# A change to a kernel

A Trainium2 kernel in Tile. Each change is traced through the code before it is run; then its result is given, and at the end why.

## The inputs

From the reference program:

~~~python
D_MODEL = 1024
BATCH = 1
SEQ = 256
DEPTH = 2
HEAD_DIM = 64
MIX_WIDTH = D_MODEL
N_HEADS_A = (MIX_WIDTH // 2) // (2 * HEAD_DIM)
DV_A = 2 * HEAD_DIM
N_HEADS_B = (MIX_WIDTH // 2) // HEAD_DIM
DILATED_PATTERNS = ((128, 1), (512, 4), (2048, 16))
N_HEADS_C = (MIX_WIDTH // 2) // HEAD_DIM
MOBA_BLOCK = 256
MOBA_TOPK = 3
MOBA_Q_CHUNK = 16
N_HEADS_D = (MIX_WIDTH // 2) // HEAD_DIM
FORGET_BIAS_INIT = 4.0
Q_BLOCK = 128
NUM_BUCKETS = 32
MAX_DISTANCE = 128
N_BIAS_HEADS = max(N_HEADS_A + N_HEADS_B, N_HEADS_C)
D_FF = -(-8 * D_MODEL // (3 * 256)) * 256
LN_EPS = 1e-5
DEEPNORM_ALPHA = (2 * DEPTH) ** 0.25
DEEPNORM_BETA = (8 * DEPTH) ** -0.25
ATTN_SCALE = HEAD_DIM ** -0.5
AB_SIZES = [N_HEADS_A * 2 * HEAD_DIM, N_HEADS_A * 2 * HEAD_DIM, N_HEADS_A * DV_A,
            N_HEADS_B * HEAD_DIM, N_HEADS_B * HEAD_DIM, N_HEADS_B * HEAD_DIM]
CD_SIZES = [N_HEADS_C * HEAD_DIM] * 3 + [N_HEADS_D * HEAD_DIM] * 3 + [N_HEADS_D]
IN_AB = sum(AB_SIZES)
NA_KH = 8
def setup_inputs(seed=0):
    out = dict(first_inputs(seed))
    for name, value in second_inputs(seed + 1).items():
        if name != "x":
            out[name + "_2"] = value
    return out
def setup_inputs(seed=0):
    import zlib
    import numpy as np
    out = dict(_drawn_inputs(seed))
    spreads = {}
    factors = {'b_ada': 3.955,
     'diff_subln_g': 8.0,
     'forget_b': 32.056,
     'b_ada_2': 2.797,
     'norm_g_2': 8.0,
     'qk_norm_g_2': 8.0,
     'na_rpb_2': 8.0,
     'wa_sink_2': 8.0}
    for name, (base, spread) in spreads.items():
        noise = np.random.default_rng([zlib.crc32(name.encode()), seed]).standard_normal(out[name].shape)
        drawn = base * np.exp(spread * noise) if base else spread * noise
        out[name] = jnp.asarray(drawn.astype(out[name].dtype))
    for name, factor in factors.items():
        out[name] = (out[name] * factor).astype(out[name].dtype)
    return out
~~~

## The kernel

This version passes the check below. Parts that the changes do not touch are left out, as marked.

~~~python
import itertools
import math
from contextlib import ExitStack
import numpy as np
import concourse.bass as bass
import concourse.tile as tile
from concourse import mybir
F32 = mybir.dt.float32
NOSYNC = mybir.DependencyInfo(mybir.DependencyClass.NoSync, mybir.DependencyReason.DATA)
F32R = mybir.dt.float32r
BF16 = mybir.dt.bfloat16
I32 = mybir.dt.int32
AF = mybir.ActivationFunctionType
OP = mybir.AluOpType
AX = mybir.AxisListType
T = 256
WIDE = T + 2
EDGE = 8
D = 1024
KT = 8
FT = 22
ALPHA = 4.0 ** 0.25
LN_EPS = 1e-5
NORM_EPS = 1e-6
BIG = 3.0e38
MASKED = -1.0e30
def rows(ap):
    return ap.rearrange("p a (b c) -> p (a b) c", c=128)
def back(ap):
    return rows(ap)[:, :, ::-1]
class Late:
    count = 0
    def __init__(self, centred):
        Late.count += 1
        self.centred = centred
        self.scales, self.done = ("scales", Late.count), ("h", Late.count)
class Job:
    def __init__(self, th, steps, mv, common, hold=False):
        self.th, self.steps, self.mv, self.common, self.hold = th, steps, mv, common, hold
        self.key = tuple(part[0] for step in steps for part in step)
        self.s = 0 if th == "x" else 1
        self.begun = False
        self.outs, self.full, self.bank = {}, {}, None
class Block:
    def __init__(self, ctx, tc, a):
        self.tc, self.nc, self.a = tc, tc.nc, a
        ps = bass.MemoryType.PSUM
        self.const = ctx.enter_context(tc.tile_pool(name="const", bufs=1))
        self.work = ctx.enter_context(tc.tile_pool(name="work", bufs=1))
        self.psum = ctx.enter_context(tc.tile_pool(name="psum", bufs=1, space=ps))
        self.dram = ctx.enter_context(tc.tile_pool(name="dram", bufs=1, space=bass.MemoryType.DRAM))
        self.n = 0
        self.store = {}
        self.units = 0
        self.tail = False
        self.clock = 0.0
        self.threads = []
        self.open_units = 0
        self.next_start = 0.0
        self.locked = False
        self.acc = {}
        self.fences = {}
        self.fenced = 0
        self.events = set()
        self.flip = 0
        self.both = False
        self.joint = None
        self.gu = {}
        self.ones = self.const.tile([128, 1], F32, name="ones")
        self.hmem = self.const.tile([128, 2, KT, 2 * T + 2 * EDGE], F32R, name="hmem")
        self.slot = 1
    def t(self, tag, shape, dt=F32, bufs=1):
        self.n += 1
        return self.work.tile(list(shape), dt, name=f"{tag}_{self.n}", tag=tag, bufs=bufs)
    def page(self, tag="tr", shape=(128, 2, 256), dt=F32):
        return self.t(tag, shape, dt, bufs=PAGES[tag])
    def small(self, shape, dt=F32):
        return self.t("small", shape, dt, bufs=16)
    def p(self, tag, shape):
        self.n += 1
        return self.psum.tile(list(shape), F32, name=f"ps_{tag}_{self.n}", tag="ps_" + tag, bufs=BANKS[tag])
    def mm(self):
        return self.p("mm", (128, 2, 256))
    def dma(self, out, in_):
        self.nc.sync.dma_start(out, in_)
    def load_const(self, name, dt=F32):
        src = self.a[name]
        t = self.const.tile(list(src.shape), dt, name="c_" + name)
        self.dma(t, src)
        return t
    def mul(self, out, left, right, start=True, stop=True):
        self.tc.keep_in_program_order(self.nc.tensor.matmul(out, left, right, start=start, stop=stop))
        n = math.prod(right.shape[1:])
        self.clock += max(0.109, n / 2400) if right.dtype == F32R else 2 * max(0.109, n / 1200)
    def flop(self, out, in_):
        self.tc.keep_in_program_order(self.nc.tensor.transpose(out, in_, self.ident))
        self.clock += 0.109
    def lat(self, what):
        return LAT["x" if self.phase[0] == "x" else "b"][what]
    def after(self, us):
        return ("at", self.clock + us)
    def split(self, hi, lo, src, eng=None):
        return (self.nc.scalar.copy(hi, src), (eng or self.nc.vector).tensor_tensor(out=lo, in0=src, in1=hi.bitcast(F32), op=OP.subtract))
    def fence(self, ins, exempt=4):
        self.fences[ins.ins.engine] = ins.ins, exempt
        self.fenced = 0
    def behind(self, ins):
        prev, exempt = self.fences.get(ins.ins.engine, (None, 0))
        if prev is not None and self.fenced > exempt:
            self.tc.add_manual_dep(ins.ins, prev.name, NOSYNC, reason="not before a norm that others wait for")
    def weight(self, unit):
# ... lines 112 to 117 left out
        raw = self.t("raw", src.shape, bufs=RAWS)
        self.dma(raw, src)
        wh = self.t("wh", src.shape, F32R, bufs=6)
        wl = self.t("wl", src.shape, F32R, bufs=6)
        self.fenced += 1
        for ins in self.split(wh, wl, raw, self.nc.gpsimd if self.phase[0] in POOL and self.units % POOL_OF == 0 else self.nc.vector):
            self.behind(ins)
        self.store[unit] = (wh, wl, self.units)
        self.units += 1
        return wh, wl
    def feat(self, out, w, c0, h, hk, first, last, k0=0, k1=None):
        wh, wl = w
        hh, hl = h
        nk = wh.shape[1]
        for k in range(nk)[k0:k1]:
            a, b = wh[:, k, c0:c0 + 128], wl[:, k, c0:c0 + 128]
            mv, ml = hh(hk + k), hl(hk + k)
            self.mul(out, a, mv, first and k == 0, False)
            self.mul(out, b, mv, False, False)
            self.mul(out, a, ml, False, last and k == nk - 1)
    def feats(self, name, blocks, h, parts):
        ps = self.mm()
        for j, b in enumerate(blocks):
            for i, (k0, nk) in enumerate(parts):
                unit = name + (b, k0, nk)
                yield ("w", (unit,))
                self.feat(ps[:, j, :], self.weight(unit), 0, h, k0 - parts[0][0], i == 0, i == len(parts) - 1)
        return ps
    def products(self, th, name, blocks, mv, parts, common, hold=False):
        steps = [[(name + (b, k0, nk), j, 0, k0 - parts[0][0], i == 0, i == len(parts) - 1)]
                 for j, b in enumerate(blocks) for i, (k0, nk) in enumerate(parts)]
        job = Job(th, steps, mv, common, hold)
        yield ("j", job)
        return job
    def h_mv(self, k, hl, s):
        return self.hmem[:, hl, k, EDGE:EDGE + 2 * T] if s is None else self.hmem[:, hl, k, EDGE + s * T:EDGE + s * T + T]
    def piece(self, out, part, mv, s, ks):
        unit, _, c0, hk, first, last = part
        wh, wl = self.weight(unit)
        for k in ks:
            a, b = wh[:, k, c0:c0 + 128], wl[:, k, c0:c0 + 128]
            mh, ml = mv(hk + k, 0, s), mv(hk + k, 1, s)
            self.mul(out, a, mh, first and k == 0, False)
            self.mul(out, b, mh, False, False)
            self.mul(out, a, ml, False, last and k == unit[-1] - 1)
    def alone(self, job):
        if not job.begun:
            job.begun = True
            job.bank = self.mm()
        for part in job.steps.pop(0):
            job.outs[part[1]] = job.bank[:, part[1], :]
            self.piece(job.bank[:, part[1], :], part, job.mv, job.s, range(part[0][-1]))
        return not job.steps
    def together(self, jx, jc):
        parts = [part for step in jx.steps for part in step]
        todo = []
        for part in parts:
            n = part[0][-1]
            todo += [(part, range(n // 2)), (part, range(n // 2, n))]
        if jx.hold:
            a, b = parts
            n = a[0][-1]
            m = max(0, 6 - n)
            todo = [(a, range(n - 1)), (b, range(m)), (a, range(n - 1, n)), (b, range(m, n))]
        for i, (part, ks) in enumerate(todo):
            j = part[1]
            if j not in jx.full:
                jx.full[j] = jc.full[j] = bank = self.mm()
                jx.outs[j], jc.outs[j] = bank[:, 0, :], bank[:, 1, :]
            self.pace([(len(ks),)])
            self.piece(jx.full[j], part, jx.mv, None, ks)
            if i < len(todo) - 1:
                yield
    def burst(self, name, pairs, h, emit):
        banks = [self.mm() if i < 2 else self.p("s", (128, 2, 256)) for i in range(len(pairs))]
        units = [name + (p[0], 0, KT) for p in pairs]
        yield ("w", tuple(units))
        ws = [self.weight(u) for u in units]
        hh, hl = h
        for k in range(KT):
            for ps, (wh, wl) in zip(banks, ws):
                self.mul(ps[:, 0, :], wh[:, k, :], hh(k), k == 0, False)
                self.mul(ps[:, 0, :], wl[:, k, :], hh(k), False, False)
                self.mul(ps[:, 0, :], wh[:, k, :], hl(k), False, k == KT - 1)
        for i, p in enumerate(pairs):
            unit = name + (p[1], 0, KT)
            yield ("w", (unit,))
            self.feat(banks[i][:, 1, :], self.weight(unit), 0, h, 0, True, True)
            emit(i, banks[i])
    def early(self, name, pairs, late, emit):
        banks = [[self.p(t, (128, WIDE)) for _ in range(2)] for t in ("mm", "s", "o")]
        flat = [(name + (b, 0, KT), ps) for p, pair in zip(pairs, banks) for b, ps in zip(p, pair)]
        hh, hl = (self.hmem[:, i, :, late.wide] for i in range(2))
        def part(ps, w, ks):
            wh, wl = w
            for k in ks:
                self.mul(ps, wh[:, k, :], hh[:, k, :], k == 0, False)
                self.mul(ps, wl[:, k, :], hh[:, k, :], False, False)
                self.mul(ps, wh[:, k, :], hl[:, k, :], False, k == KT - 1)
        def post(i):
            t = self.page()
            cols = self.small((128, 2, 2))
            for j, ps in enumerate(banks[i]):
                self.nc.vector.tensor_copy(cols[:, j, :], ps[:, late.cols:late.cols + 2])
                self.nc.vector.tensor_tensor(out=t[:, j, :], in0=ps[:, late.rest:late.rest + T], in1=late.bc[:, 0, :],
                                             op=OP.mult)
                if late.centred is False:
                    self.nc.vector.scalar_tensor_tensor(out=t[:, j, :], in0=late.bc[:, 1, :], scalar=cols[:, j, 0:1],
                                                        in1=t[:, j, :], op0=OP.mult, op1=OP.add)
            emit(i, t, cols[:, :, 1])
# ... lines 228 to 278 left out
    def spread(self, out, col):
        self.flop(out, col.to_broadcast([128, 128]))
    def copy(self, out, in_):
        self.flip ^= 1
        if self.flip and self.both:
            self.nc.vector.tensor_copy(out, in_)
        else:
            self.nc.scalar.copy(out, in_)
    def silu_rows(self, name):
        t = self.t("cb", (128, D), bufs=2)
        self.dma(t, self.a[name].to_broadcast([128, D]))
        self.nc.scalar.activation(t, t, AF.Silu)
        return t
# ... lines 292 to 351 left out
    def ada_new(self, key):
        acc = self.const.tile([128, KT], F32, name="ada_" + "_".join(map(str, key)))
        self.store[key] = acc
        return acc
    def ada_load(self, src):
        raw = self.t("adaw", (128, D), bufs=2)
        self.dma(raw, src)
        return raw
    def ada_dot(self, acc, j, raw, v):
        with self.tc.high_priority(offset=DOT):
            ins = self.nc.vector.scalar_tensor_tensor(out=self.junk, in0=raw, scalar=1.0, in1=v, op0=OP.mult,
                                                      op1=OP.mult, accum_out=acc[:, j:j + 1], saturate=False)
        self.tc.keep_in_program_order(ins)
        self.behind(ins)
    def new_h(self, slot=None):
        if slot is None:
            slot = self.slot = 1 - self.slot
        return tuple(self.hmem[:, i, :, EDGE + slot * T:EDGE + slot * T + T] for i in range(2))
    def affine_split(self, hh, hl, src, k0, a, b):
        nc = self.nc
        h32 = self.page()
        for j in range(2):
            nc.scalar.activation(hh[:, k0 + j, :T], src[:, j, :], AF.Identity, bias=b[:, k0 + j:k0 + j + 1],
                                 scale=a[:, k0 + j:k0 + j + 1])
            nc.gpsimd.tensor_scalar(out=h32[:, j, :], in0=src[:, j, :], scalar1=a[:, k0 + j:k0 + j + 1],
                                    scalar2=b[:, k0 + j:k0 + j + 1], op0=OP.mult, op1=OP.add)
        nc.vector.tensor_tensor(out=hl[:, k0:k0 + 2, :T], in0=h32, in1=hh[:, k0:k0 + 2, :T].bitcast(F32),
                                op=OP.subtract)
    @staticmethod
    def ops(h):
        hh, hl = h
        return (lambda k: hh[:, k, :T]), (lambda k: hl[:, k, :T])
    def add_to(self, key, src, mp, eng):
        if mp == 0:
            acc = self.t("acc", (128, 256), bufs=3)
            eng.tensor_tensor(out=acc, in0=src[:, 0, :], in1=src[:, 1, :], op=OP.add)
            self.acc[key] = [acc]
        elif mp < 3:
            acc = self.acc[key][0]
            for j in range(2):
                eng.tensor_tensor(out=acc, in0=acc, in1=src[:, j, :], op=OP.add)
        else:
            self.acc[key].append(src)
    def feed(self, key, x, mp, sums=False, exempt=4):
        xs = x[:, 2 * mp:2 * mp + 2, :]
        sq = self.page()
        ins = self.nc.scalar.activation(sq, xs, AF.Square)
        if mp == 3:
            self.fence(ins, exempt)
        self.add_to((key, 1), sq, mp, self.nc.vector)
        if sums:
            self.add_to((key, 0), xs, mp, self.nc.gpsimd)
    def total(self, out, tiles):
        for i, t in enumerate(tiles):
            self.mul(out, t, self.ones, i == 0, i == len(tiles) - 1)
# ... lines 407 to 424 left out
    def ln_start(self, x):
        self.nc.vector.tensor_scalar(out=x, in0=x, scalar1=ALPHA, scalar2=None, op0=OP.mult)
# ... lines 427 to 446 left out
    def ln_late(self, g, b, sh, sc):
        nc = self.nc
        late = Late(False)
        self.n += 1
        late.a, late.b = (self.t("late", (128, KT), bufs=2) for _ in range(2))
        nc.vector.tensor_tensor(out=late.a, in0=g, in1=sc, op=OP.mult)
        nc.vector.tensor_tensor(out=late.b, in0=b, in1=sc, op=OP.mult)
        nc.vector.tensor_tensor(out=late.b, in0=late.b, in1=sh, op=OP.add)
        return late
# ... lines 456 to 505 left out
    def rms(self, th, x, a, b, late=None, covered=False):
# ... lines 507 to 539 left out
        return h
    def ffn(self, h, wi, wo, emit, gate, last_gate=None):
        nc = self.nc
        late = isinstance(h, Late)
        hf = None if late else self.ops(h)
        per = 12
        for i0 in range(0, FT, per):
            ni = min(per, FT - i0)
            gu = []
            def gated(j, ps, b=None):
# ... lines 550 to 552 left out
                sg = self.page()
                if b is None:
                    nc.scalar.activation(sg[:, 0, :], ps[:, 0, :], AF.Silu)
                    nc.vector.tensor_tensor(out=sg[:, 1, :], in0=sg[:, 0, :], in1=ps[:, 1, :], op=OP.mult)
# ... lines 557 to 560 left out
                self.split(gh[:, j % 2, :], gl[:, j % 2, :], sg[:, 1, :])
            pairs = [(2 * i, 2 * i + 1) for i in range(i0, i0 + ni)]
            n = 0
            if late and i0 == 0:
                n = 3
                yield from self.early(wi, pairs[:n], h, gated)
                hf = self.ops(h.h)
            for j in range(n, ni):
                gated(j, (yield from self.feats(wi, pairs[j], hf, ((0, KT),))))
            gf = (lambda k, gu=gu: gu[k // 2][0][:, k % 2, :]), (lambda k, gu=gu: gu[k // 2][1][:, k % 2, :])
            left = -(-(FT - i0 - ni) // per)
            yield ("need", gate if left or last_gate is None else last_gate)
            parts = [(i0 + k, min(6, ni - k)) for k in range(0, ni, 6)]
            for mp in range(4):
                blocks = (2 * mp, 2 * mp + 1)
                if late and mp < 2 and len(parts) == 1:
                    units = tuple(wo + (b,) + parts[0] for b in blocks)
                    yield ("w", units)
                    two = [self.p(tag, (128, 256)) for tag in ("mm", "s")]
                    for ks in ((0, -1), (-1, None)):
                        for u, ps in zip(units, two):
                            self.feat(ps, self.weight(u), 0, gf, 0, True, True, *ks)
                else:
                    ps = yield from self.feats(wo, blocks, gf, parts)
                    two = [ps[:, j, :] for j in range(2)]
                emit(left, mp, two)
    def ffn_pair(self, th, wi, wo, emit, gate):
        nc = self.nc
        i0 = 0
        for ni in PARTS:
            gu = [self.gu.setdefault((wi, i), []) for i in range(i0, i0 + ni)]
            def tile(i, gu=gu):
                if not gu[i]:
                    gu[i] += [self.page("g", dt=F32R), self.page("g", dt=F32R)]
                return gu[i]
            for j in range(ni):
                job = yield from self.products(th, wi, (2 * (i0 + j), 2 * (i0 + j) + 1), self.h_mv, ((0, KT),), True)
                if job.full and th == "c":
                    continue
                sg = self.page()
                gh, gl = tile(j)
                if job.full:
                    nc.scalar.activation(sg, job.full[0], AF.Silu)
                    nc.vector.tensor_tensor(out=sg, in0=sg, in1=job.full[1], op=OP.mult)
                    self.split(gh, gl, sg)
                else:
                    nc.scalar.activation(sg[:, 0, :], job.outs[0], AF.Silu)
                    nc.vector.tensor_tensor(out=sg[:, 1, :], in0=sg[:, 0, :], in1=job.outs[1], op=OP.mult)
                    self.split(gh[:, job.s, :], gl[:, job.s, :], sg[:, 1, :])
            yield ("need", gate)
            left = i0 + ni < FT
            for mp in range(4):
                if th == "x" and not left and mp == TAIL_FROM:
                    self.tail = True
                job = yield from self.products(th, wo, (2 * mp, 2 * mp + 1), lambda k, hl, s, t=tile: t(k)[hl] if s is None else t(k)[hl][:, s, :],
                                               ((i0, ni),), True, mp == 0)
                emit(left, mp, [job.outs[0], job.outs[1]])
            i0 += ni
        if th == "x":
            self.tail = False
    def add_gated(self, x, gate, mp, ps):
        for j in range(2):
            k = 2 * mp + j
            self.nc.vector.scalar_tensor_tensor(out=x[:, k, :], in0=ps[j], scalar=gate[:, k:k + 1],
                                                in1=x[:, k, :], op0=OP.mult, op1=OP.add)
    def rows_of(self, jobs):
        nc = self.nc
        total = sum(qk[0][1].shape[-1] for qk, *_ in jobs)
        s = self.p("s", (128, total))
        e = self.page("e", (128, total))
        at = 0
        for qk, *_ in jobs:
            w = qk[0][1].shape[-1]
            for i, (q, k) in enumerate(qk):
                self.mul(s[:, at:at + w], q, k, i == 0, i == len(qk) - 1)
            at += w
        at = 0
        for _, b, init, nm, _ in jobs:
            w = math.prod(b.shape[1:])
            x, y = (t[:, at:at + w] for t in (e, s))
            if len(b.shape) == 3:
                x, y = (t.rearrange("p (a b) -> p a b", b=b.shape[2]) for t in (x, y))
            nc.vector.tensor_tensor_reduce(out=x, in0=y, in1=b, scale=-1.0, scalar=BIG if init is None else init,
                                           op0=OP.add, op1=OP.min, accum_out=nm)
            at += w
        at = 0
# ... lines 647 to 651 left out
    def turn(self, e):
        nk = e.shape[-1] // 128
        pt = self.p("t", (128, nk, 128))
        for k in range(nk):
            self.flop(pt[:, k, :], e[:, k * 128:k * 128 + 128])
        out = self.page("pt", (128, nk, 128))
        self.copy(out, pt)
        return out
    def values(self, out, pt, vs):
        for i, v in enumerate(vs):
            self.mul(out, pt[:, i, :], v, i == 0, i == len(vs) - 1)
    def oturn(self, h, osb, k0, scale=None):
# ... lines 664 to 675 left out
    def normed(self, po, sm):
        nc = self.nc
        r = self.small((128, 4, 2))
        nc.vector.reciprocal(r, sm)
        osb = self.page("osb", (128, 2, 4, 64))
        for qt in range(2):
            nc.vector.tensor_tensor(out=osb[:, qt], in0=po[:, qt], in1=r[:, :, qt, None].to_broadcast([128, 4, 64]),
                                    op=OP.mult)
        return osb.rearrange("p a b c -> p a (b c)")
    def attend(self, groups, done, gate=None):
        todo = [(gi, u) for gi, (units, _) in enumerate(groups) for u in units]
        count = [len(units) for units, _ in groups]
# ... lines 688 to 728 left out
    def tables(self):
# ... lines 730 to 742 left out
        self.scratch = self.dram.tile([16, 384], F32, name="scratch")
# ... lines 744 to 746 left out
        s = self.const.tile([128, 2], F32, name="lam_s")
        nc.vector.tensor_reduce(out=s, in_=pr, axis=AX.X, op=OP.add)
        nc.scalar.activation(s, s, AF.Exp)
        self.neg_lam = self.const.tile([128, 1], F32, name="neg_lam")
# ... lines 751 to 756 left out
    def bias_tile(self, row):
        b = self.t("bias", (128, 256), bufs=3)
        sc = self.scratch
        self.dma(b, bass.AP(sc.tensor, sc.offset + row * 384, [[1, 128], [1, 256]]))
        return b
    def project(self, name, h, grp):
        nc = self.nc
        late = isinstance(h, Late)
        res = self.res[grp] = {}
        def keep(i, ps, b=None):
            kind = "qqkkvv"[i]
            sb = self.page("g")
            if b is not None:
                for j in range(2):
                    nc.vector.tensor_scalar(out=back(sb[:, j:j + 1, :]) if kind == "q" else rows(sb[:, j:j + 1, :]),
                                            in0=rows(ps[:, j:j + 1, :]), scalar1=b[:, j:j + 1],
                                            scalar2=0.125 if kind == "q" else 1.0, op0=OP.add, op1=OP.mult)
            elif kind == "q":
                nc.scalar.activation(back(sb), rows(ps), AF.Copy, scale=0.125)
            else:
                self.copy(sb, ps)
            res.setdefault(kind, []).append(sb)
        pairs = [(grp * 8 + 2 * i, grp * 8 + 2 * i + 1) for i in range(4)]
# ... lines 780 to 794 left out
    def head_ops(res, h):
        c, j, p0 = h // 4, (h % 4) // 2, 64 * (h % 2)
        return res["q"][c][p0:p0 + 64, j, :], res["k"][c][p0:p0 + 64, j, :]
    def causal_jobs(self, q, k, b, nm, sm):
        return [([(q[:, qt * 128:qt * 128 + 128], k[:, 0:qt * 128 + 128])], b[:, 0:256] if qt else b[:, b.shape[1] - 128:],
                 None, nm[:, qt:qt + 1], sm[:, qt:qt + 1]) for qt in range(2)]
    def keys(self, k, p0):
        kk = self.page("kk", (128,) + tuple(k.shape[1:]), F32R)
        here, there = kk[p0:p0 + 64], kk[64 - p0:128 - p0]
        self.nc.scalar.copy(here, k)
        self.nc.gpsimd.tensor_tensor(out=there, in0=k, in1=here.bitcast(F32), op=OP.subtract)
        return kk.rearrange("p a b -> p (a b)")
    def queries(self, q, p0):
        qq = self.page("qq", (128, 2, q.shape[1]), F32R)
        for p in (p0, 64 - p0):
            self.nc.scalar.copy(qq[p:p + 64, 0, :], q)
        self.nc.gpsimd.memset(qq[64 - p0:128 - p0, 1, :].bitcast(F32), 0.0)
        self.nc.gpsimd.tensor_tensor(out=qq[p0:p0 + 64, 1, :], in0=q, in1=qq[p0:p0 + 64, 0, :].bitcast(F32),
                                     op=OP.subtract)
        return qq[:, 0, :], qq[:, 1, :]
# ... lines 815 to 885 left out
        def finish(k, g):
            osb = self.normed(g["po"], g["sm"])
            yield self.lat("norm")
            if "o" not in box:
                box["o"] = self.new_h()
            self.oturn(box["o"], osb, k)
# ... lines 892 to 896 left out
    def forget(self, h):
        nc = self.nc
        raw = self.page(shape=(128, KT, 8))
        self.dma(raw, self.a["w_fd"])
        wh = self.const.tile([128, KT, 8], F32R, name="wfd_h")
        wl = self.const.tile([128, KT, 8], F32R, name="wfd_l")
# ... lines 903 to 911 left out
        fb = self.const.tile([128, 8], F32, name="fb")
# ... lines 913 to 933 left out
        for at, name in ((0, "cum"), (256, "cum_back")):
# ... lines 935 to 939 left out
            c = self.const.tile([128, 2, 8], F32, name=name)
# ... lines 941 to 945 left out
    def fox_bias(self, hd):
        nc = self.nc
        ps = self.p("t", (128, 384))
        for tt in range(2):
            self.spread(ps[:, tt * 128:tt * 128 + 128], self.neg_cum[:, tt, hd:hd + 1])
        b = self.t("bias", (128, 384), bufs=3)
        nc.vector.scalar_tensor_tensor(out=b[:, 0:256], in0=ps[:, 0:256], scalar=self.cum_back[:, 1, hd:hd + 1],
                                       in1=self.causal, op0=OP.add, op1=OP.add)
        nc.vector.scalar_tensor_tensor(out=b[:, 256:384], in0=ps[:, 0:128], scalar=self.cum_back[:, 0, hd:hd + 1],
                                       in1=self.causal[:, 128:256], op0=OP.add, op1=OP.add)
        return b
    def block1(self, x, cx, ct):
        nc = self.nc
        for l in range(2):
            self.phase = ("b", l)
            P = lambda g: self.store[("a1", l, g)]
# ... lines 962 to 968 left out
            def first():
                yield ("need", ("qkv", 0, l))
                yield ("need", "tables")
                yield from self.attend(self.attn_diff(box) if l == 0 else self.attn_heads(0, box, 0, self.moba_bias),
                                       ("att", 0, l))
                yield ("need", ("qkv", 1, l))
                if l == 1:
                    yield ("need", "forget")
                yield from self.attend(self.attn_heads(1, box, 4, self.dilated_bias if l == 0 else self.fox_bias),
                                       ("att", 1, l))
# ... lines 979 to 990 left out
            def emit(mp, ps):
                self.add_gated(x, P(2), mp, ps)
                self.late_tile(h, x, mp)
                self.feed("b", x, mp, True)
# ... lines 995 to 1028 left out
    def consts1(self):
        self.ident = self.load_const("ident")
        self.nc.vector.memset(self.ones, 1.0 / D)
        self.ln_g = self.load_const("ln_g")
        self.ln_b = self.load_const("ln_b")
        self.b_ada_2 = self.load_const("b_ada_2")
        self.norm_g = self.load_const("norm_g_2")
        self.causal = self.t("swap", (128, 256))
        self.dma(self.causal, self.a["causal"])
    def dilated_bias(self, hd):
        return self.bias_tile(4 + hd)
    def moba_bias(self, hd):
        return self.bias_tile(hd if hd < 4 else 8 + hd)
    def half_out(self, name, o, k0, emit):
        of = self.ops(o)
        for mp in range(4):
            unit = name + (mp, k0, 4)
            yield ("w", (unit,))
            ps = self.mm()
            w = self.weight(unit)
            for j in range(2):
                self.feat(ps[:, j, :], w, j * 128, of, k0, True, True)
            emit(mp, [ps[:, j, :] for j in range(2)])
    def consts2(self):
# ... lines 1053 to 1059 left out
        self.zeros = self.const.tile([128, 1], F32, name="zeros")
# ... lines 1061 to 1063 left out
        self.sink = self.const.tile([128, 2, 8], F32, name="sink")
        nc = self.nc
        self.dma(self.sink, self.a["wa_sink_2"].to_broadcast([128, 16]).rearrange("p (a b) -> p a b", a=2))
        self.nsink = self.const.tile([128, 2, 8], F32, name="nsink")
        nc.vector.tensor_scalar(out=self.nsink, in0=self.sink, scalar1=-1.0, scalar2=None, op0=OP.mult)
        for l in range(2):
            for i in (0, 2):
                g = self.qkg[:, l, i:i + 1]
                nc.vector.tensor_scalar(out=g, in0=g, scalar1=0.125, scalar2=None, op0=OP.mult)
    def head_norm(self, tiles, l, done, turned=None):
        nc = self.nc
        flat = [t[:, j, :] for t, *_ in tiles for j in range(t.shape[1])]
        tot = len(flat)
        v = self.small((128, 2, tot, 2))
        for i0 in range(0, tot, 4):
# ... lines 1079 to 1099 left out
        def widen():
            if len(wides) < tot:
                wides.append(self.page(shape=(128, 2, 2, 64)))
                nc.scalar.copy(wides[-1], r[:, :, len(wides) - 1, :, None].to_broadcast([128, 2, 2, 64]))
# ... lines 1104 to 1118 left out
        yield self.after(1.0)
        self.events.add(done)
    def rope(self, t, turned):
        nc = self.nc
        n = t.shape[1]
        ps = self.p("s", (128, 2, 256))
        for j in range(n):
            self.mul(ps[:, j, :], self.rot, t[:, j, :])
        tmp = self.page(shape=(128, n, 256))
        cs = [(back if turned else rows)(c[:, None, :]) for c in (self.cos, self.sin)]
        for j in range(n):
            nc.vector.tensor_tensor(out=rows(tmp[:, j:j + 1, :]), in0=rows(ps[:, j:j + 1, :]), in1=cs[1], op=OP.mult)
            nc.vector.tensor_tensor(out=rows(t[:, j:j + 1, :]), in0=rows(t[:, j:j + 1, :]), in1=cs[0], op=OP.mult)
        nc.vector.tensor_tensor(out=t, in0=t, in1=tmp, op=OP.add)
    def ffn2(self, th, x, l, s, feed, late=None):
        P = lambda g: self.store[(th, l, g)]
        g0 = 0 if s == 0 else 6
        if late is None:
            yield ("need", ("x", l, g0))
            h = yield from self.rms(th, x, P(g0 + 1), P(g0), covered=s == 0 and l == 1)
# ... lines 1139 to 1142 left out
        def emit(n_left, mp, ps):
            self.add_gated(x, P(g0 + 2), mp, ps)
            if n_left == 0 and feed:
                self.feed(th, x, mp, exempt=1)
            elif n_left == 0 and s == 1:
                self.dma(self.a["out"][:, 2 * mp:2 * mp + 2, :], x[:, 2 * mp:2 * mp + 2, :])
        w = ("w_ffn_up_2", l, s), ("w_ffn_down_2", l, s), emit, ("x", l, g0 + 2)
        yield from self.ffn_pair(th, *w) if late is None else self.ffn(h, *w)
    def out2(self, th, name, k0, emit, common):
        for mp in range(4):
            job = Job(th, [[(name + (mp, k0, 4), j, j * 128, k0, True, True) for j in range(2)]], self.h_mv, common)
            yield ("j", job)
            emit(mp, [job.outs[0], job.outs[1]])
    def kv(self, th, h, l):
        nc = self.nc
        hf = self.ops(h)
        s = 0 if th == "x" else 1
        if ("kT", l) not in self.store:
            self.store[("kT", l)] = [self.page("kT") for _ in range(5)]
        kT = self.store[("kT", l)]
        def keep(i, job, j):
            if not job.full:
                self.copy(kT[i][:, s, :], job.outs[j])
            elif th == "x":
                self.copy(kT[i], job.full[j])
        for i in range(2):
            job = yield from self.products(th, ("w_in_2", l), (8 + 2 * i, 9 + 2 * i), self.h_mv, ((0, KT),), True)
            for j in range(2):
                keep(2 * i + j, job, j)
        job = yield from self.products(th, ("w_in_2", l), (12, 13), self.h_mv, ((0, KT),), True)
        keep(4, job, 0)
        vt = self.page(shape=(128, 256))
        nc.scalar.copy(vt, job.outs[1])
        yield self.after(0.9)
        pt = self.p("t", (128, 2, 128))
        for tt in range(2):
            self.flop(pt[:, tt, :], vt[:, tt * 128:tt * 128 + 128])
        vb = self.page("g", (128, 2, 128))
        self.copy(vb, pt)
        self.spawn(self.head_norm([(kT[i][:, s:s + 1, :], 1 if i < 4 else 3, i == 4 and th == "x") for i in range(5)],
                                  l, ("k", th, l), False), HN)
        ps = yield from self.toks(("w_v_2", l), 0, hf)
        va = [self.page("g")]
        self.copy(va[0], ps)
# ... lines 1187 to 1191 left out
    def qproj(self, th, l):
        self.store[("q", th, l)] = qs = []
        for kind in range(2):
            for ci in range(2):
                job = yield from self.products(th, ("w_in_2", l), (4 * kind + 2 * ci, 4 * kind + 2 * ci + 1), self.h_mv,
                                               ((0, KT),), l == 0)
                sb = self.page("g")
                if not job.full:
                    self.copy(back(sb), rows(job.bank))
                else:
                    for j in range(2):
                        self.copy(back(sb[:, j:j + 1, :]), rows(job.outs[j][:, None, :]))
                qs.append(sb)
            self.spawn(self.head_norm([(q, 2 * kind, kind == 1 and th == "x") for q in qs[2 * kind:]], l,
                                      ("q", th, l, kind), True), HN)
        self.events.add(("free", th, l))
    def attn2(self, th, l, box, kind):
# ... lines 1209 to 1213 left out
        def make(hd):
            i, kt, kp = (hd // 2, kT[hd // 2], 64 * (hd % 2)) if kind == 0 else (hd % 4, kT[4], 64 * (hd // 4))
            bias = None
            if th == "x":
                bias = self.na_bias(l, hd) if kind == 0 else self.wmask
            if kind == 0 or hd % 4 == 0:
                kk = self.keys(kt[kp:kp + 64, 0 if th == "x" else 1:2, :], kp)
            else:
                kk = made[hd - 1][1]
            return kp, kk, self.queries(qs[i // 2][kp:kp + 64, i % 2, :], kp), bias
# ... lines 1224 to 1255 left out
        def finish(gi, g):
            sm, nm = g["sm"], g["nm"]
            if kind:
                nc.vector.tensor_tensor(out=nm, in0=nm, op=OP.add,
                                        in1=self.sink[:, l, 4 * gi:4 * gi + 4, None].to_broadcast([128, 4, 2]))
                nc.scalar.activation(nm, nm, AF.Exp)
                nc.vector.tensor_tensor(out=sm, in0=sm, in1=nm, op=OP.add)
            osb = self.normed(g["po"], sm)
            yield self.lat("norm")
            if "o" not in box:
                box["o"] = self.new_h(0 if th == "x" else 1)
            self.oturn(box["o"], osb, 4 * kind + 2 * gi)
# ... lines 1268 to 1274 left out
    def na_bias(self, l, hd):
        nc = self.nc
        b = self.t("bias", (128, 640), bufs=3)
        nc.gpsimd.memset(b[:, 384:], 0.0)
        src = self.a["rpb"]
        row = (l * 8 + hd) * 17 + 5
        self.dma(b[:, :384], bass.AP(src.tensor, src.offset + row * 64 - 48, [[1, 128], [1, 384]]))
        b6 = b[:, :384].rearrange("p (a b) -> p a b", a=6)
        nc.gpsimd.tensor_tensor(out=b6, in0=b6, in1=self.nmask[:, None, :].to_broadcast([128, 6, 64]), op=OP.add)
        return b
    def stream(self, th, x):
        for l in range(2):
            if th == "x":
                self.phase = ("x", l)
            P = lambda g: self.store[(th, l, g)]
# ... lines 1290 to 1296 left out
            def attention():
                for s in ("xc" if th == "x" else "c"):
                    yield ("need", ("k", s, l))
                    yield ("need", ("v", s, l))
                for kind in range(2):
                    yield ("need", ("q", th, l, kind))
                    yield from self.attend(self.attn2(th, l, box, kind), ("att", th, l, kind), ("free", th, l))
# ... lines 1304 to 1307 left out
            def emit(mp, ps):
                self.add_gated(x, P(5), mp, ps)
            late = None
            if l == 1:
                yield ("need", ("x", l, 6))
                late = Late(True)
                late.a, late.b = P(7), P(6)
            def emit_last(mp, ps):
                self.add_gated(x, P(5), mp, ps)
                if late is not None:
                    self.late_tile(late, x, mp)
                self.feed(th, x, mp)
            yield from self.out2(th, ("w_out_2", l), 0, emit, l == 0)
            yield ("need", ("att", th, l, 1))
            if th == "x" and l == 0:
                self.tail = True
            yield from self.out2(th, ("w_out_2", l), 4, emit_last, l == 0)
            if th == "x":
                self.tail = False
            yield from self.ffn2(th, x, l, 1, l == 0, late)
    def second(self, ct):
        nc = self.nc
        self.dma(ct, self.a["ctx_2"])
        self.consts2()
        for mp in range(4):
            self.feed("c", ct, mp)
        yield from self.stream("c", ct)
    def lead(self, xt, cx, ct):
        yield from self.block1(xt, cx, ct)
        yield from self.stream("x", xt)
    def until(self, ev):
        while ev not in self.events:
            next(self.ada, None)
    def spawn(self, gen, prio=1, name=None):
        self.threads.append({"gen": gen, "tok": ("at", 0.0), "prio": prio, "name": name})
    def step(self, t):
        tok = t["tok"] = next(t["gen"], None)
        if tok is None:
            self.threads.remove(t)
        elif tok[0] == "need" and tok[1][0] in ("a1", "x") and t["name"] == "x":
            self.until(tok[1])
    def pace(self, units):
        now, self.paced = self.paced, self.clock
        if self.calm:
            return
        self.credit += RATE[self.phase] * (sum(u[-1] for u in units) if self.phase[0] == "x" else self.clock - now)
        for _ in range(MOST):
            if self.credit >= 1:
                self.credit -= 1
                next(self.ada, None)
    def common(self, units):
        if self.phase[0] != "x":
            return units[0][0].endswith("_2")
        name, l, i = units[0][:3]
        return l == 0 or (name.startswith("w_ffn") and i == 0) or (name == "w_in_2" and i >= 8) or name == "w_v_2"
    def meet(self, behind):
        if self.tail and behind < TAIL:
            return None
        two = {t["name"]: t["tok"][1] for t in self.threads if t["name"] in ("x", "c") and t["tok"][0] == "j"}
        if len(two) < 2 or any(j.begun or not j.common for j in two.values()) or two["x"].key != two["c"].key:
            return None
        return two["x"], two["c"]
    def main(self, gen):
        self.spawn(gen, 0, "x")
        behind, limit = 0, C_FIRST
        while self.threads:
            best = None
            for t in self.threads:
                kind, *arg = t["tok"]
                prio, ready = t["prio"], self.clock
                if kind == "need":
                    if arg[0] not in self.events:
                        continue
                elif kind == "slot":
                    if self.open_units >= DEPTH:
                        continue
                elif kind == "lock":
                    if self.locked:
                        continue
                elif kind == "at":
                    ready = max(arg[0], self.clock)
                elif kind == "j" and self.joint:
                    if t["name"] != "x":
                        continue
                    prio = 10
                elif arg[0].common if kind == "j" else self.common(arg[0]):
                    n = 1 if kind == "j" else len(arg[0])
                    if kind == "j" and self.meet(behind):
                        if t["name"] != "x":
                            continue
                    elif behind + n > (TAIL if self.tail else X_AHEAD) if t["name"] == "x" else behind - n < -limit:
                        continue
                    prio = 10 if t["name"] == "x" else 9 if behind > (TAIL if self.tail else 0) else 11
                else:
                    prio = 10 if t["name"] == "x" else 11
                if best is None or (ready, prio) < best[:2]:
                    best = (ready, prio, t)
            if best is None:
                for t in self.threads:
                    if t["tok"][0] == "need" and t["tok"][1][0] in ("a1", "x"):
                        self.until(t["tok"][1])
                        break
                else:
                    raise RuntimeError([(t["name"], t["tok"]) for t in self.threads])
                continue
            self.clock, _, t = best
            kind, *arg = t["tok"]
            if kind == "j":
                job = arg[0]
                if not self.joint and job.common and (two := self.meet(behind)):
                    self.joint = (two, self.together(*two))
                if self.joint:
                    two, gen = self.joint
                    if next(gen, self) is self:
                        self.joint = None
                        for name in "xc":
                            self.step(next(t for t in self.threads if t["name"] == name))
                    continue
                self.pace([job.steps[0][0][0]] if t["name"] == "x" else ())
                if job.common:
                    behind += 1 if t["name"] == "x" else -1
                    if t["name"] == "x":
                        limit = C_AHEAD
                if self.alone(job):
                    self.step(t)
                continue
            self.pace(arg[0] if kind == "w" and t["name"] == "x" else ())
            if kind == "w":
                if self.common(arg[0]):
                    behind += len(arg[0]) if t["name"] == "x" else -len(arg[0])
                    if t["name"] == "x":
                        limit = C_AHEAD
            self.step(t)
    def run(self):
        nc = self.nc
        a = self.a
        xt = self.const.tile([128, KT, T], F32, name="x_res")
        ct = self.const.tile([128, KT, T], F32, name="c_res")
        cx = self.silu_rows("c")
        self.junk = self.const.tile([128, D], mybir.dt.float8e4, name="junk")
# ... lines 1448 to 1453 left out
BANKS = {"mm": 2, "s": 2, "t": 2, "o": 2}
RATE = {('b', 0): 0.306, ('f', 0): 0.238, ('b', 1): 0.144, ('f', 1): 0.103, ('x', 0): 0.0719, ('x', 1): 0.0562}
PAGES = {"g": 14, "kT": 5, "e": 4, "pt": 3, "osb": 2, "tr": 4, "kk": 3, "qq": 3}
CREDIT = -5
RAWS = 3
DOT = -300
MOST = 3
GAP = {'b': 2.5, 'f': 0, 'x': 1.1}
HELD = 6
POOL = "b"
POOL_OF = 4
X_AHEAD = 4
C_AHEAD = 4
C_FIRST = 4
TAIL = 6
TAIL_FROM = 1
PARTS = (4, 6, 6, 6)
BURST = 4
DEPTH = 4
HN = 2
ATT = {'x': 2, 'c': 1}
LAT = {'b': {'add': 2.0, 'rsqrt': 3.6, 'h': 2.3, 'soft': 2.1, 'diff': 2.8, 'turn': 1.4, 'norm': 2.3}, 'x': {'add': 2.6, 'rsqrt': 3.5, 'h': 0.8, 'soft': 2.7, 'split': 1.9, 'turn': 1.4, 'norm': 2.3}}
# ... lines 1476 to 1508 left out
        ax, half, i = f // 32, (f % 32) // 16, f % 16
# ... lines 1510 to 1526 left out
    def feat(v):
        v = v.reshape(v.shape[:-1] + (-1, 128))
        return np.moveaxis(v, -1, 0)
    def cols(w, m=128):
        lead = w.shape[:-2]
        w = w.reshape(lead + (w.shape[-2] // 128, 128, -1, m))
        return np.moveaxis(w, -2, -4).swapaxes(-3, -2)
    def gate_up(w):
        lead = w.shape[:-1]
        w = w.reshape(lead + (2, FT, 128)).swapaxes(-3, -2)
        return cols(w.reshape(lead + (2 * FT * 128,)))
    def ada(w):
        L, d, m = w.shape
        return w.transpose(0, 2, 1).reshape(L, m // 128, 128, d).transpose(0, 2, 1, 3)
# ... lines 1541 to 1571 left out
def kernel(**inputs):
# ... lines 1573 to 1577 left out
    for name, v in arrays.items():
        args[name] = nc.dram_tensor("in_" + name, v.shape, mybir.dt.from_np(v.dtype), kind="ExternalInput").ap()
    args["out"] = nc.dram_tensor("out", (128, KT, T), F32, kind="ExternalOutput").ap()
# ... lines 1581 to 1587 left out
~~~

## The check

Each version is built for the chip and then run in the instruction-level simulator with its race detector on. The run must end, and the outputs must be finite and agree with the reference within bounds. A version can fail by a data race, a semaphore race, a deadlock, NaN or inf, wrong values, a read of memory that it has not written, or a refusal by the build. The simulator fills memory that was never written with NaN and refuses most reads of bytes that still belong to an earlier tile. Tile gives a tile its slot at its first write; tiles of one tag take their slots in the order in which the code first writes them, while other ready work may be reordered; a deadlock over slots is found when the kernel is built. The race detector takes semaphore waits and drains, with what follows from them, as order. Queue order serves between TensorE's matmuls and transposes, except in the row-tile case below; on another engine it does not order a compute instruction's write after an earlier compute instruction's read, whatever the distance. It also counts as data races, when nothing orders them, two engines on one PSUM bank and 32-partition quadrant, reads included; two matmuls from different row tiles of one tiling mode into one bank and quadrant; and two Pool instructions in which different Q7 cores both read or both write the same 16 partitions, the cores being counted from each operand's start partition. A wait on an engine's compute instruction covers its earlier compute instructions. Most reads of SBUF or PSUM bytes last written under another tensor's name are refused, padding included.

## Change 1, to the kernel above

~~~diff
--- before.py
+++ after.py
@@ -39,7 +39,7 @@
         self.th, self.steps, self.mv, self.common, self.hold = th, steps, mv, common, hold
         self.key = tuple(part[0] for step in steps for part in step)
         self.s = 0 if th == "x" else 1
-        self.begun = False
+        self.begun = self.rows = False
         self.outs, self.full, self.bank = {}, {}, None
 class Block:
     def __init__(self, ctx, tc, a):
@@ -160,7 +160,30 @@
             self.mul(out, a, mh, first and k == 0, False)
             self.mul(out, b, mh, False, False)
             self.mul(out, a, ml, False, last and k == unit[-1] - 1)
+    def fresh(self, th, name, pairs, mv, common):
+        if th != "x":
+            for i, blocks in enumerate(pairs):
+                yield i, (yield from self.products(th, name, blocks, mv, ((0, KT),), common))
+            return
+        job = Job(th, [[(name + (b, 0, KT), j, 0, 0, True, True) for j, b in enumerate(sum(pairs, ()))]], mv, common)
+        job.rows = True
+        yield ("j", job)
+        for i in range(2):
+            half = Job(th, [], mv, common)
+            half.outs = {j: job.outs[2 * i + j] for j in range(2)}
+            yield i, half
     def alone(self, job):
+        if job.rows:
+            parts = job.steps[0]
+            if not job.begun:
+                job.begun = True
+                job.left = list(range(0, KT, 2))
+                for part, tag in zip(parts, ("mm", "mm", "s", "s")):
+                    job.outs[part[1]] = self.p(tag, (128, 256))
+            k = job.left.pop(0)
+            for part in parts:
+                self.piece(job.outs[part[1]], part, job.mv, job.s, (k, k + 1))
+            return not job.left
         if not job.begun:
             job.begun = True
             job.bank = self.mm()
@@ -593,10 +616,9 @@
                 if not gu[i]:
                     gu[i] += [self.page("g", dt=F32R), self.page("g", dt=F32R)]
                 return gu[i]
-            for j in range(ni):
-                job = yield from self.products(th, wi, (2 * (i0 + j), 2 * (i0 + j) + 1), self.h_mv, ((0, KT),), True)
+            def done(j, job):
                 if job.full and th == "c":
-                    continue
+                    return
                 sg = self.page()
                 gh, gl = tile(j)
                 if job.full:
@@ -607,6 +629,17 @@
                     nc.scalar.activation(sg[:, 0, :], job.outs[0], AF.Silu)
                     nc.vector.tensor_tensor(out=sg[:, 1, :], in0=sg[:, 0, :], in1=job.outs[1], op=OP.mult)
                     self.split(gh[:, job.s, :], gl[:, job.s, :], sg[:, 1, :])
+            pairs = [(2 * (i0 + j), 2 * (i0 + j) + 1) for j in range(ni)]
+            n = 0
+            if i0 == 0:
+                n = 2
+                for tok in self.fresh(th, wi, pairs[:2], self.h_mv, True):
+                    if tok[0] == "j":
+                        yield tok
+                    else:
+                        done(*tok)
+            for j in range(n, ni):
+                done(j, (yield from self.products(th, wi, pairs[j], self.h_mv, ((0, KT),), True)))
             yield ("need", gate)
             left = i0 + ni < FT
             for mp in range(4):
@@ -1165,10 +1198,12 @@
                 self.copy(kT[i][:, s, :], job.outs[j])
             elif th == "x":
                 self.copy(kT[i], job.full[j])
-        for i in range(2):
-            job = yield from self.products(th, ("w_in_2", l), (8 + 2 * i, 9 + 2 * i), self.h_mv, ((0, KT),), True)
-            for j in range(2):
-                keep(2 * i + j, job, j)
+        for tok in self.fresh(th, ("w_in_2", l), [(8, 9), (10, 11)], self.h_mv, True):
+            if tok[0] == "j":
+                yield tok
+            else:
+                for j in range(2):
+                    keep(2 * tok[0] + j, tok[1], j)
         job = yield from self.products(th, ("w_in_2", l), (12, 13), self.h_mv, ((0, KT),), True)
         keep(4, job, 0)
         vt = self.page(shape=(128, 256))
@@ -1391,7 +1426,7 @@
                         continue
                     prio = 10
                 elif arg[0].common if kind == "j" else self.common(arg[0]):
-                    n = 1 if kind == "j" else len(arg[0])
+                    n = (4 if arg[0].rows and not arg[0].begun else 1 - arg[0].rows) if kind == "j" else len(arg[0])
                     if kind == "j" and self.meet(behind):
                         if t["name"] != "x":
                             continue
@@ -1425,7 +1460,7 @@
                     continue
                 self.pace([job.steps[0][0][0]] if t["name"] == "x" else ())
                 if job.common:
-                    behind += 1 if t["name"] == "x" else -1
+                    behind += (0 if job.begun else 4) if job.rows else 1 if t["name"] == "x" else -1
                     if t["name"] == "x":
                         limit = C_AHEAD
                 if self.alone(job):
~~~

### Trace

1. The hunks, in order.
   - `Job.__init__` gains `rows`.
   - `fresh` (new): c keeps one two-block job per pair. x gets one job of four blocks and hands out two half jobs.
   - `alone`: a rows job takes four PSUM tiles `(128, 256)`, tags mm, mm, s, s, and does two k per trip.
   - `ffn_pair`: the body becomes `done(j, job)`; the first two pairs of group 0 go through `fresh`.
   - `kv`: pairs (8, 9) and (10, 11) go through `fresh` into `kT[0..3]`.
   - `main`: a rows job weighs 4 before it begins and 0 after, and `behind` grows by 4 once.

2. Generator protocol. For x, `fresh` yields `("j", job)`, then `(0, half)` and `(1, half)`. For c, `products` yields `("j", job)` inside `yield i, (yield from ...)`. The callers test `tok[0] == "j"`; the integers 0 and 1 fail that test and go to `done(*tok)` or `keep(2 * tok[0] + j, ...)`. Half 0 holds outs 0 and 1, half 1 holds outs 2 and 3. For kv, `sum(pairs, ())` is (8, 9, 10, 11), so kT[0..3] receive blocks 8 to 11 as before. For the FFN it is (0, 1, 2, 3): outs 0 and 1 are gate and up of pair 0. The mapping holds.

3. Arithmetic of a rows job. `range(0, KT, 2)` gives 0, 2, 4, 6. Trip 0 runs k = 0, 1 for four parts with `first` True, so the start flag falls on k 0 only. Trip 6 runs k = 6, 7; `k == unit[-1] - 1` is 7, so the stop flag falls on the last product. Every part covers 8 k with three products each. `return not job.left` turns True after k = 6. Steps are not popped, so `job.steps[0][0][0]` in `pace` stays valid: four calls of weight 8, as four units gave before.

4. Does interleaving four accumulation groups clear one another's partial sums? The Trainium skill's PSUM page says a first matmul clears written-bits over its whole bank and quadrants. Each group here is its own tile, and PSUM tiles are padded to one bank, so the four starts hit four banks. In the old job two blocks shared a bank, but one ended before the other began. No clearing occurs.

5. Reads of the results. In `done`, `job.full` is empty for a half, so Silu reads outs[0] (128 × 256 fp32 in PSUM) into `sg[:, 0, :]`, and the multiply has one SBUF and one PSUM input. `gh[:, job.s, :]` uses s = 0 for x and 1 for c. `half` carries th "x", so s = 0. `kT[i][:, s, :]` is written by `copy`. Can c have a `full` job here with nobody filling x's half? `meet` requires equal keys; x has four units and c two, so joint work is impossible for these pairs, and each thread writes its own half. Both halves of each g tile are written before joint `wo` products read them, since x's `wo` job comes after all its pairs, and c's likewise.

6. Weights. A rows job asks `self.weight(unit)` for four units each trip. wh and wl have 6 slots and HELD is 6; the body of `weight` is partly left out. Four units loaded in sequence fit in six slots. Four live units need four wh and four wl at once, so the rows job by itself makes no slot cycle here.

7. PSUM slots are the sharp question. From trip 0 to trip 6 x holds both mm and both s banks. If another thread's code first writes an mm or s tile between the trips, that write waits for a release that needs x's later matmuls. `keep_in_program_order` puts those behind it: a cycle. Who can run between trips? A begun rows job has prio 10. `9 if behind > (TAIL if self.tail else 0) else 11` gives c prio 9 once `behind` is positive.

8. First FFN, l = 0. c may run ahead until `behind - n < -limit` with limit 4, so it can stop at -4, having done pairs 0 and 1. x then starts: -4 + 4 = 0, not above 4. Now `behind` is 0, c has prio 11, x continues at 10. After the four trips both stand at pair 2 with equal keys, and `meet` joins them.

9. Next, kv at l = 0, after the FFN. At `mp == TAIL_FROM` x sets `self.tail`, and `meet` refuses while `behind < TAIL`. x runs mp 1, 2, 3 alone: six steps, so `behind` is 6. Then tail is False, and c has prio 9. x's rows job needs `behind + 4 <= 4`, so it waits until c has done its six units (6 · 6 · 3 · 0.109 = 11.8 us). x's norm (LAT: 2.6 + 3.5 + 0.8) is over within that time.

10. At that moment `behind` is 0, x begins, `behind` becomes 4, and c enters its own norm. A trip costs 4 · 2 · 3 · 0.109 = 2.62 us. Can c reach its `j` token, with prio 9, before trip 4? If the norm (`rms`, partly left out) waits with add, rsqrt and h from `LAT`: the add wait of 2.6 ends at the end of trip 1; the rsqrt wait of 3.5 runs past trip 2 (another 2.62) and ends by trip 3; c's h wait of 0.8 then starts while x is ready now. `best` compares ready time first, so x takes trip 4. c's job comes after x's last product. The margin rests on these latencies.

11. PSUM use by c's norm itself during the trips: its tag stands in left-out lines. `early` holds mm, s and o and `spread` in `fox_bias` uses t, which fits a norm on t, but no printed line fixes this for `rms`. Attention and `rope` take s; c's attention of a layer ends before its second `out2`, which precedes the next FFN. For kv, x's key norms are spawned after its rows job, and c's after c's own job.

12. FFN s = 1 at l = 0 follows `out2` with the tail set, x up to 4 ahead; c catches up in four jobs of 2.62 us, and x starts again at 0 with c just entering its norm: step 10's sequence. At l = 1, s = 1, `late` sends x to `ffn` and not to `fresh`. The FFN at l = 1, s = 0 repeats step 9.

13. Could the new weight of 4 stall `main`? x is skipped only while `behind` exceeds 0, and then c has earlier common units to do that do not need x's unstarted job. The counter returns to 0.

14. Weighing. Values, indices, written-bits and operands close by steps 2 to 5. The only serious danger is a slot deadlock from holding mm and s across four trips (steps 7 and 10). The printed priorities allow it in principle, but the traced clock brings c's `j` after trip 4 each time, and at the first FFN c's prio of 11 excludes it. The riskiest new access is the four held banks; the line that closes it is `if best is None or (ready, prio) < best[:2]:`, with x always ready at the current clock. The forecast is a pass, with deadlock as the main alternative.

Verdict before the run: it passes the check (chance of passing: 60 in 100).

### Result

The version deadlocked.

~~~text
DeadlockException: Deadlock detected!
Tile bias_3498_21413 (needed by I-21414, InstMemset from kernel.py::1313) is waiting for a slot of tag 'bias' of pool 'work' (bufs=3); all of that tag's slots are held by bias_3461_21267, bias_3473_21314, bias_3478_21332.
Tile wh_2468_14946 (needed by I-14948, InstTensorCopy from kernel.py::103) is waiting for a slot of tag 'wh' of pool 'work' (bufs=6); all of that tag's slots are held by wh_2426_14585, wh_2429_14597, wh_2432_14609, wh_2435_14621, wh_2456_14873, wh_2460_14904.
Tile ps_mm_2442_14686 (needed by I-14687, InstMatmult from kernel.py::92) is waiting for a slot of tag 'ps_mm' of pool 'psum' (bufs=2); all of that tag's slots are held by ps_mm_2421_14579, ps_mm_2422_14580.
Tile raw_2483_15033 (needed by I-15034, InstDMACopy from kernel.py::85) is waiting for a slot of tag 'raw' of pool 'work' (bufs=3); all of that tag's slots are held by raw_2467_14944, raw_2472_14979, raw_2479_15017.
Tile adaw_2462_14920 (needed by I-14921, InstDMACopy from kernel.py::85) is waiting for a slot of tag 'adaw' of pool 'work' (bufs=2); all of that tag's slots are held by adaw_2450_14798, adaw_2451_14832.
If the tiles on a line above must be live at the same time, raise bufs= for their tag or give some of them another tag.
  line 1616, in kernel: with tile.TileContext(nc) as tc:
~~~

## Trying a fix

Step 7 found this cycle. `ps_mm_2421` and `ps_mm_2422` are the rows job's banks; `ps_mm_2442` is first written by a matmul from `mul`, coded between trips. The `wh` line shows its four weights, 2426 to 2435. Step 10's clock gave no guarantee; the trips must be indivisible.

~~~diff
--- before.py
+++ after.py
@@ -178,11 +178,12 @@
             if not job.begun:
                 job.begun = True
-                job.left = list(range(0, KT, 2))
                 for part, tag in zip(parts, ("mm", "mm", "s", "s")):
                     job.outs[part[1]] = self.p(tag, (128, 256))
-            k = job.left.pop(0)
-            for part in parts:
-                self.piece(job.outs[part[1]], part, job.mv, job.s, (k, k + 1))
-            return not job.left
+            for k in range(0, KT, 2):
+                if k:
+                    self.pace([(2 * len(parts),)])
+                for part in parts:
+                    self.piece(job.outs[part[1]], part, job.mv, job.s, (k, k + 1))
+            return True
         if not job.begun:
             job.begun = True
@@ -1426,4 +1427,6 @@
                         continue
                     prio = 10
+                elif kind == "j" and arg[0].rows and any(u["tok"][0] == "j" and u["tok"][1].begun for u in self.threads if u is not t):
+                    continue
                 elif arg[0].common if kind == "j" else self.common(arg[0]):
                     n = (4 if arg[0].rows and not arg[0].begun else 1 - arg[0].rows) if kind == "j" else len(arg[0])
~~~

No thread can code a matmul between the four trips, so both mm banks finish before the next request. The new `elif` closes the reverse cycle: a half-done c job holding one mm bank while x asks for two. At -1 or -3 c may still run, so this wait ends. The new `elif` leaves the `prio` default alone and has only `continue`. The risk left is a norm in left-out lines holding mm or s across a yield. Chance of passing: 77 in 100.

The patched version passed the check.

The run confirms that the patched version builds and passes; it was not run on a chip. The patch cures the fault for the check and gives up the turns of every other thread between trips, including those that need no mm or s bank. "must be indivisible" is too strong: by the slot rule it should be enough to bar other threads' first writes to mm and s tiles between the trips. "No thread can code a matmul between the four trips" covers the threads that `main` picks; `pace` can still advance `self.ada` between the trips, and the lines of that generator are left out. The `elif` was not tested alone. `burst` likewise can hold both mm banks across yields; its callers, and so what keeps other threads off those banks, are in left-out lines.

## Why change 1 failed

TensorE instructions stay in the order in which `keep_in_program_order` in `mul` receives them, and a tile takes its slot at its first write. So when every holder of a full PSUM tag still has matmuls to be coded, a first write to that tag must not be coded before them; the rule comes from that call and the message. The message does not name the thread that coded the matmul into `ps_mm_2442`; that it was c is inferred from the printed selection. Before the change one job held one of the two mm banks between its steps, which left one for the other thread.

On a chip. The build stops while the instructions are being ordered, so no program exists and nothing reaches a chip.

The trace in hindsight. Step 7 found the cycle and step 10 dismissed it: "c's job comes after x's last product." That rested on an assumed sequence of three waits in c's norm; the step itself called the margin dependent on latencies. `LAT` only sets when a thread becomes ready; it excludes nobody. The printed selection has no test that keeps c out while x's rows job is in flight, and outside the tail a positive `behind` gives c priority 9 against x's 10.

Step 8 assumed that c always reaches -4 before x starts. If c stands at -2, x's start makes it 2, and c again wins with 9. No printed line makes x wait for -4. Nor did any step visit the reverse order, c begun with one mm bank when x asks for two, which the `elif` of the patched version guards.

Step 14's "brings c's `j` after trip 4 each time" falls with step 10, and so do step 12's repeats of that sequence. Its claim that c's prio of 11 excludes c at the first FFN falls with step 8. The line that it says closes the access, `if best is None or (ready, prio) < best[:2]:`, does the opposite: a `j` of c that is ready at the same clock with 9 wins over x's 10.

To carry over. When jobs hold PSUM slots across scheduler turns and the threads together can ask for more slots of a tag than it has, look for a line that keeps a first write beyond the free slots from being coded before the holders' remaining matmuls, as long as matmuls keep program order. A modelled latency is not such a line.
